# A change to a kernel

A Trainium2 kernel in Tile. Each change is traced through the code before it is run; then its result is given, and at the end why.

## The inputs

From the reference program:

~~~python
D_MODEL = 1024
BATCH = 1
SEQ = 1024
DEPTH = 1
DEC_BATCH = 1
DEC_SEQ = 32
PAST_LEN = 256
CHUNK = 64
N_HEADS = 8
HEAD_DIM = 64
SB_WIDTH = N_HEADS * HEAD_DIM
CONV_WIDTH = 512
CONV_K = 3
PLE_DIM = 256
D_FF = 4 * D_MODEL
Q_BLOCK = 128
EPS = 1e-6
SPLITS = tuple(int(s) for s in np.cumsum([SB_WIDTH, SB_WIDTH, SB_WIDTH, CONV_WIDTH, CONV_WIDTH, CONV_WIDTH, D_MODEL]))
N_PROJ = 3 * SB_WIDTH + 3 * CONV_WIDTH + 2 * D_MODEL
kernel_name = "stick_breaking_shortconv_griffin_step"
_drawn_inputs = setup_inputs
def setup_inputs(seed: int = 0) -> dict:
    key = jax.random.key(seed)
    ks = jax.random.split(key, 24)
    f32 = jnp.float32
    n = lambda k, shape, s: jax.random.normal(k, shape, f32) * s
    return {
        "x_prompt": n(ks[0], (BATCH, SEQ, D_MODEL), 1.0),
        "x_sample": n(ks[1], (DEC_BATCH, DEC_SEQ, D_MODEL), 1.0),
        "p_prompt": n(ks[2], (DEPTH, BATCH, SEQ, PLE_DIM), 1.0),
        "p_sample": n(ks[3], (DEPTH, DEC_BATCH, DEC_SEQ, PLE_DIM), 1.0),
        "cache_k": n(ks[4], (DEPTH, DEC_BATCH, PAST_LEN, N_HEADS, HEAD_DIM), 1.0),
        "cache_v": n(ks[5], (DEPTH, DEC_BATCH, PAST_LEN, N_HEADS, HEAD_DIM), 1.0),
        "cache_conv": n(ks[6], (DEPTH, DEC_BATCH, CONV_K - 1, CONV_WIDTH), 1.0),
        "g_mix": 1.0 + n(ks[7], (DEPTH, D_MODEL), 0.02),
        "w_in": n(ks[8], (DEPTH, D_MODEL, N_PROJ), D_MODEL ** -0.5),
        "conv_w": n(ks[9], (DEPTH, CONV_K, CONV_WIDTH), CONV_K ** -0.5),
        "w_attn_out": n(ks[10], (DEPTH, SB_WIDTH, D_MODEL), SB_WIDTH ** -0.5),
        "w_conv_out": n(ks[11], (DEPTH, CONV_WIDTH, D_MODEL), CONV_WIDTH ** -0.5),
        "w_o": n(ks[12], (DEPTH, D_MODEL, D_MODEL), D_MODEL ** -0.5),
        "g_ffn": 1.0 + n(ks[13], (DEPTH, D_MODEL), 0.02),
        "w_up": n(ks[14], (DEPTH, D_MODEL, D_FF), D_MODEL ** -0.5),
        "w_down": n(ks[15], (DEPTH, D_FF, D_MODEL), D_FF ** -0.5),
        "g_ple": 1.0 + n(ks[16], (DEPTH, D_MODEL), 0.02),
        "w_ple_gate": n(ks[17], (DEPTH, D_MODEL, D_MODEL), D_MODEL ** -0.5),
        "w_ple": n(ks[18], (DEPTH, PLE_DIM, D_MODEL), PLE_DIM ** -0.5),
        "g_final": 1.0 + n(ks[19], (D_MODEL,), 0.02),
    }
def setup_inputs(seed=0):
    import zlib
    import numpy as np
    out = dict(_drawn_inputs(seed))
    spreads = {}
    factors = {'g_ffn': 3.448, 'g_ple': 8.0, 'g_final': 2.839}
    for name, (base, spread) in spreads.items():
        noise = np.random.default_rng([zlib.crc32(name.encode()), seed]).standard_normal(out[name].shape)
        drawn = base * np.exp(spread * noise) if base else spread * noise
        out[name] = __import__('jax').numpy.asarray(drawn.astype(out[name].dtype))
    for name, factor in factors.items():
        out[name] = (out[name] * factor).astype(out[name].dtype)
    return out
~~~

## The kernel

This version passes the check below. Parts that the changes do not touch are left out, as marked.

~~~python
from contextlib import ExitStack
from functools import partial
import concourse.bass as bass
import concourse.tile as tile
from concourse import mybir
from concourse.masks import make_identity
from concourse._compat import with_exitstack
F32 = mybir.dt.float32
F32R = mybir.dt.float32r
AF = mybir.ActivationFunctionType
ALU = mybir.AluOpType
PSUM = bass.MemoryType.PSUM
P = 128
D = 1024
KD = D // P
SEQ = 1024
DEC = 32
T = SEQ + DEC
TT = T // 3
NTT = 3
PAST = 256
NH = 8
HD = 64
SB = 512
CW = 512
PLE = 256
DFF = 4096
NSET_ = DFF // (2 * P)
EPS = 1e-6
HALVES = ("B11", "B21", "B22", "T1", "T2", "T3", "T4")
NBUF = 34
RB = 4
# ... lines 33 to 41 stand in the diff
ORDER = "LSAFBFG"
START = 2.5
MM = {mybir.EngineType.Activation, mybir.EngineType.PE, mybir.EngineType.DVE, mybir.EngineType.Pool}
@with_exitstack
def tile_step(
    ctx: ExitStack,
    tc: tile.TileContext,
    xf, xr_, pT, ckT, cache_v, vecs,
    w_in, w_attn_out, w_conv_out, w_o, w_up, w_down, w_ple_gate, w_ple,
    y_main, y_last, k_out, v_out, v_sample, conv_out,
):
    nc = tc.nc
    cpool = ctx.enter_context(tc.tile_pool(name="cpool", bufs=1))
    bpool = ctx.enter_context(tc.tile_pool(name="bpool", bufs=NBUF))
    wraw = ctx.enter_context(tc.tile_pool(name="wraw", bufs=RB))
    wsp = ctx.enter_context(tc.tile_pool(name="wsp", bufs=2))
    dpool = ctx.enter_context(tc.tile_pool(name="dpool", bufs=1, space=bass.MemoryType.DRAM))
    def blk(name, dt=F32, shape=None):
        return bpool.tile(shape or [P, T], dt, tag="B", name=name)
    ts = [slice(t * TT, (t + 1) * TT) for t in range(NTT)]
    ident = cpool.tile([P, P], F32, name="ident")
    make_identity(nc, ident)
    ones = cpool.tile([P, P], F32, name="ones")
    nc.vector.memset(ones, 1.0)
    eps_t = cpool.tile([P, 1], F32, name="eps_t")
    nc.vector.memset(eps_t, EPS)
    keep = cpool.tile([P, DEC], F32, name="keep")
    drop = cpool.tile([P, DEC], F32, name="drop")
    for m_, a_, b_ in ((keep, 1.0, 0.0), (drop, 0.0, 1.0)):
        nc.gpsimd.memset(m_, a_)
        for p_ in range(4):
            r_ = m_[32 * p_ : 32 * p_ + 32, :]
            nc.gpsimd.affine_select(
                r_, r_, pattern=[[-1, DEC]], compare_op=ALU.is_gt, fill=b_, base=0, channel_multiplier=1
            )
    vecT = cpool.tile([P, 52], F32, name="vecT")
    nc.scalar.dma_start(vecT, vecs)
    gmix, gffn, gple, gfin = (vecT[:, 8 * j : 8 * j + 8] for j in range(4))
    cwT = vecT[:, 32:44]
    ccT = vecT[:, 44:52]
    def raw_w(w, n, kb, name):
        raw = wraw.tile([P, kb, P], F32, tag="raw", name=f"raw_{name}")
        nc.sync.dma_start(raw, w[n])
        return raw
    def load_w(w, n, kb, name, raw=None):
# ... lines 87 to 91 left out
        nc.vector.tensor_tensor(lo, raw, hi.bitcast(F32), op=ALU.subtract)
        return hi, lo
    def gemm(ps, w, c0, xh, xl, cols, order=None):
# ... lines 95 to 98 left out
            nc.tensor.matmul(ps, wh, xh[k][:, cols], start=(k == order[0]), stop=False)
            nc.tensor.matmul(ps, wh, xl[k][:, cols], start=False, stop=False)
            nc.tensor.matmul(ps, wl, xh[k][:, cols], start=False, stop=(k == order[-1]))
    def split(src, name):
        h = blk(f"{name}h", F32R)
        l = blk(f"{name}l", F32R)
        nc.scalar.copy(h, src)
        nc.vector.tensor_tensor(l, src, h.bitcast(F32), op=ALU.subtract)
        return h, l
    TH = T // 2
    TQ = TH // 2
    halves = [slice(0, TH), slice(TH, T)]
    quarters = [slice(t * TQ, (t + 1) * TQ) for t in range(4)]
    oper = {k: [None] * 4 for k in ("B11", "B12", "B21", "B22", "T1", "T2", "T3", "T4")}
    add, sub = ALU.add, ALU.subtract
    dve, pool = nc.vector.tensor_tensor, nc.gpsimd.tensor_tensor
    raws, ws, side = {}, {}, []
    wpool, pools, turn = [None], [], [0]
    spare_ps = []
    def group(name, n=TT):
        if spare_ps:
            return spare_ps.pop(0)[:, :n]
        p_ = pools[turn[0] % len(pools)]
        turn[0] += 1
        return p_.tile([P, 384], F32, tag="g", name=name)[:, :n]
    def operand(k, j):
        oper[k][j] = d = blk(f"{k}_{j}", F32R, [P, 2, TH])
        return d
    def mix(out, a, g, b, op):
        nc.vector.scalar_tensor_tensor(out, a, g, b, op0=ALU.mult, op1=op)
    def part_t(k, j, src):
        d = operand(k, j)
        nc.scalar.copy(d[:, 0, :], src)
        dve(d[:, 1, :], src, d[:, 0, :].bitcast(F32), op=sub)
    def half_w(src, name):
        h = wpool[0].tile([P, 4, P], F32R, tag="sh", name=f"sh{name}", bufs=SHB)
        nc.scalar.copy(h, src)
        l = wpool[0].tile([P, 4, P], F32R, tag="sl", name=f"sl{name}", bufs=SHB)
        dve(l, src, h.bitcast(F32), op=sub)
        return h, l
    def even_odd(w):
        return [tuple(x[:, i::2, :] for x in w) for i in range(2)]
    def fetch_pair(s_, w, n):
        raws[s_] = [raw_w(w, i, KD, f"{s_}_{i - n}") for i in (n, n + 1)]
# ... lines 143 to 151 stand in the diff
            w.update(zip(("A11", "A12"), even_odd(load_w(None, 0, KD, f"{s_}", raw=r1))))
# ... lines 153 to 162 stand in the diff
            if g is not first or s_ not in held_p:
                steps.setdefault(n, []).append(g)
        for n in range(max(at) + 1):
            for f in steps.get(n, ()):
                f()
            yield
    held_p, c11 = {}, {}
    early_raw, early_w = {}, {}
    def early_fetch(s_, w, n):
        early_raw[s_] = raw_w(w, n, KD, f"e{s_}")
    def early_split(s_):
        early_w[s_] = even_odd(load_w(None, 0, KD, f"e{s_}", raw=early_raw.pop(s_)))
    def early_first(s_, t):
        p_ = early_ps[s_, t] = products(f"e{s_}_{t}", ((early_w[s_][0], "B11"),), quarters[t])
        nc.scalar.copy(held_p[s_][:, quarters[t]], p_)
    def early_second(s_, t):
        p_ = early_ps.pop((s_, t))
        products("", ((early_w[s_][1], "B21"),), quarters[t], p_)
        return p_
    early_ps = {}
    def products(name, terms, c, p_=None, ks=range(4), first=None, last=True):
        new = p_ is None if first is None else first
        if p_ is None:
            p_ = group(f"ps_{name}", TQ)
        n = 0
        for (wh, wl), b in terms:
            for k in ks:
                o, z = oper[b][k], last and n == len(ks) * len(terms) - 1
                on = dict(skip_group_check=not (new and last))
                nc.tensor.matmul(p_, wh[:, k, :], o[:, 0, c], start=new and n == 0, stop=False, **on)
                nc.tensor.matmul(p_, wh[:, k, :], o[:, 1, c], start=False, stop=False, **on)
                nc.tensor.matmul(p_, wl[:, k, :], o[:, 0, c], start=False, stop=z, **on)
                n += 1
        return p_
    def seven(s_, m1, m2, last, after=None):
        after = after or {}
        w = ws.pop(s_)
        u2, s5 = ([wpool[0].tile([P, TQ], F32, tag=k, name=f"{k}_{s_}{t}") for t in range(2)] for k in ("u2", "s5"))
        q = [(t, quarters[t], quarters[2 + t]) for t in range(2)]
        x, z = [None] * 2, [None] * 2
        def product(a, b, t, on=None):
            return products(f"{a}{s_}_{t}", ((w[a], b),), quarters[t], on)
        def done(k):
            after.get(k, int)()
        if s_ in held_p:
# ... lines 208 to 212 left out
            for t, a, b in q:
                x[t] = product("S2", "T2", t)
                nc.scalar.copy(u2[t], x[t])
                dve(s5[t], s5[t], p1[t], op=sub)
                yield
        else:
# ... lines 219 to 231 left out
            for t, a, b in q:
                dve(m1[:, a], product("A12", "B21", t), p1[t], op=add)
                yield
            done("11")
        for t, a, b in q:
            product("S3", "T3", t, x[t])
            if s_ in held_p:
                dve(u2[t], u2[t], p1[t], op=add)
            dve(m2[:, b], x[t], s5[t], op=sub)
            yield
        done("22")
        for t, a, b in q:
            product("S4", "B22", t, z[t])
            dve(m1[:, b], u2[t], z[t], op=sub)
            yield
        done("12")
        for t, a, b in q:
            product("A22", "T4", t, x[t])
            if s_ in held_p:
                dve(m2[:, a], x[t], p1[t], op=add)
                last(m2, a)
            else:
                last(m2, a, x[t])
            yield
            if t == 0:
                done("near")
        held_p.pop(s_, None)
        done("21")
    def after(n, *gens):
        for _ in range(n):
            yield
        for g in gens:
            yield from g
    def call(f, *a):
        f(*a)
        yield
    def run(body):
        for _ in body:
            for g in list(side):
                if next(g, g) is g:
                    side.remove(g)
# ... lines 273 to 309 left out
    def parts_x(h, c, fs=(0, 2, 4, 6, 1, 3, 5, 7)):
        for f in fs:
# ... lines 312 to 316 left out
            mix(d[:, 1, c], src, g, d[:, 0, c].bitcast(F32), sub)
    def sums_x():
        x = [dict(x11=xw[0][j][:, 0, :], x21=xw[0][j][:, 1, :], x12=xw[1][j][:, 0, :], x22=xw[1][j][:, 1, :]) for j in range(4)]
        g = [(gmix[:, 2 * j : 2 * j + 1], gmix[:, 2 * j + 1 : 2 * j + 2]) for j in range(4)]
        def scaled_t3(j):
            nc.scalar.activation(x[j]["x12"], x[j]["x12"], AF.Copy, scale=g[j][0])
            mix(x[j]["x22"], x[j]["x22"], g[j][1], x[j]["x12"], sub)
        def t1(j):
            mix(x[j]["x12"], x[j]["x11"], g[j][0], x[j]["x12"], sub)
        def t2(j):
            mix(x[j]["x11"], x[j]["x11"], g[j][0], x[j]["x22"], add)
        def t4(j):
            mix(x[j]["x21"], x[j]["x21"], g[j][1], x[j]["x11"], sub)
# ... lines 330 to 335 left out
        near, far = (0, 1), (2, 3)
        each(scaled_t3, near)
# ... lines 338 to 341 left out
        for k in ("T1", "T3"):
            parts(k, near)
# ... lines 344 to 347 left out
        yield
        yield
        parts("T2", near)
        each(t4, near)
        yield
        parts("T2", far)
        each(t4, far)
        for i in range(3):
            load_rows(i)
        yield
        parts("T4", near)
        yield
        parts("T4", far)
    def spread(r9, dst, q0):
        w = min(3 * P, T - q0 * P)
        pr = tps.tile([P, 512], F32, tag="tp", name="pr")
        for i in range(q0, q0 + 3):
            n = P if i < 8 else DEC
            dg = cpool.tile([P, P], F32, tag="dg", name="dg", bufs=3)
            nc.vector.tensor_scalar(dg, ident, r9[:, i : i + 1], None, op0=ALU.mult)
            nc.tensor.matmul(pr[:, (i - q0) * P : (i - q0) * P + n], ones, dg[:, :n], start=True, stop=True)
        if dst is not None:
            nc.scalar.copy(dst[:, q0 * P : q0 * P + w], pr[:, :w])
        return pr[:, :w]
    def stats_x():
        nc.vector.memset(ssq, 1.0)
        for i in range(9):
            n = P if i < 8 else DEC
            r = rows[i % 3][:n, :]
            nc.scalar.activation(r, r, AF.Square, accum_out=ssq[:n, i : i + 1])
            if i < 6:
                load_rows(i + 3)
            for _ in range(3 if i in (2, 5) else 1):
                yield
        nc.scalar.activation(rst, ssq, AF.Sqrt, bias=eps_t, scale=1.0 / D)
        nc.vector.reciprocal(rst, rst)
        for _ in range(3):
            yield
        for q0 in (0, 3, 6):
            spread(rst, rs, q0)
    gd = dpool.tile([16, P, T], F32, name="gd")
    NSET = DFF // (2 * P)
    NCH = 2
    NP_ = NSET // NCH
    md_ = {(k, c): dpool.tile([NP_, P, T // 2], F32, name=f"md{k}{c}") for k in HALVES for c in range(NCH)}
    def md(k, s_):
        return md_[k, s_ // NP_][s_ % NP_]
    xd = dpool.tile([KD, P, T], F32, name="xd")
    xe = dpool.tile([KD, P, T], F32, name="xe")
    td = [dpool.tile([KD // 2, P, T // 2], F32, name=f"td{k}") for k in range(4)]
    qd = dpool.tile([4, P, 2, SEQ], F32, name="qd")
    kd = dpool.tile([4, 2, P, SEQ], F32, name="kd")
    vd = dpool.tile([4, 2, P, 8 * P], F32, name="vd")
    cvd = dpool.tile([4, 2, P, T], F32, name="cvd")
    ed = dpool.tile([KD, P, T], F32, name="ed")
    oT = []
    ch, cl = [], []
    st, cst = {}, {}
    qsT, ksT, vsT = ([cpool.tile(sh, F32, name=f"{nm}s{p}") for p in range(4)] for nm, sh in (("q", [P, DEC]), ("k", [P, DEC]), ("v", [P, P])))
    for p_ in range(4):
        nc.gpsimd.memset(vsT[p_], 0.0)
    vlast = cpool.tile([64, 4, 2, 4], F32, name="vlast")
    def feed(units):
        got = {}
        def fetch(upto):
            for i in range(len(units)):
                if i <= upto and i not in got:
                    got[i] = units[i][0]()
        fetch(1)
        w = units[0][1](got[0])
        yield
        for i, (_, _, body, (at, ahead), then) in enumerate(units):
            it, n, last = body(w), 0, i + 1 == len(units)
            while True:
                if n == at:
                    fetch(i + ahead)
                if n == then and not last:
                    w = units[i + 1][1](got[i + 1])
                size = next(it, it)
                if size is it:
                    break
                n += 1
                yield size
    def scaled(m, by=None):
        if by is None:
            dve(m, m, rs, op=ALU.mult)
        else:
            nc.vector.scalar_tensor_tensor(m, m, by, rs, op0=ALU.mult, op1=ALU.mult)
    def keys_or_queries(nm, p, m):
        scaled(m, HD**-0.5 if nm == "q" else None)
        yield
        yield
        d = [qd[p, :, i, :] if nm == "q" else kd[p, i] for i in range(2)]
# ... lines 441 to 444 left out
        if nm == "k":
            nc.sync.dma_start(k_out[p], m)
            for _ in range(4):
# ... lines 448 to 450 left out
        dve(l.bitcast(F32R), l, h.bitcast(F32), op=sub)
        nc.sync.dma_start(d[1], l)
        yield
    def values(p, m):
        scaled(m)
        for _ in range(3):
# ... lines 457 to 460 left out
        dve(dv[:, 1:], m[:, : SEQ - 1], m[:, 1:SEQ], op=sub)
# ... lines 462 to 470 left out
        for q0 in (0, 4):
            pt = tps.tile([P, 4, P], F32, tag="tp", name=f"pt_v{p}_{q0}")
            for i in range(4):
                nc.tensor.transpose(pt[:, i, :], dv[:, (q0 + i) * P : (q0 + i + 1) * P], ident)
            for j in range(2):
                h, src = vs[j][:, q0 : q0 + 4, 0:64], pt[:, :, 64 * j : 64 * j + 64]
                nc.scalar.copy(h, src)
                dve(vs[j][:, q0 : q0 + 4, 64:128], src, h.bitcast(F32), op=sub)
# ... lines 479 to 481 left out
    def conv_in(nb, m):
# ... lines 483 to 488 left out
        nc.sync.dma_start(conv_out[nb, 1], u[:, T - 2 :])
# ... lines 490 to 498 left out
        mix(y[:, 1:], u[:, : T - 1], w1, y[:, 1:], add)
        nc.vector.tensor_scalar(s, e[:, 0:2], w0, None, op0=ALU.mult)
        mix(s, e[:, 1:3], w1, s, add)
        yield
        mix(y[:, 2:], u[:, : T - 2], w0, y[:, 2:], add)
        mix(y[:, SEQ : SEQ + 2], e[:, 2:4], w2, s, add)
        yield
    def conv_gate(nb, m):
# ... lines 507 to 509 left out
        for _ in range(3):
# ... lines 511 to 515 left out
        dve(m.bitcast(F32R), m, h.bitcast(F32), op=sub)
# ... lines 517 to 525 left out
    def follow(nm, n, ms, wait=0):
        gens = []
        for p, m in zip((n, n + 1), ms):
# ... lines 529 to 532 left out
            elif nm == "cc":
                cst["cc", p] = m
                gens.append(call(scaled, m))
            else:
                gens.append({"cx": conv_in, "cb": conv_gate, "g": gate_done}[nm](p, m))
        side.extend([after(wait, gens[0]), after(wait + {"v": 6, "cx": 8, "cb": 7, "g": 3}.get(nm, 1), gens[1])])
    def first_gates():
# ... lines 540 to 548 left out
        for n, (s_, i, t) in enumerate(order):
# ... lines 550 to 564 left out
            if n == 4:
                side.append(sums_x())
            elif n in (6, 7):
                prepare_plain("i1", n - 6)
            elif n == 8:
                fetch_in(2)
                side.append(prepare("i2"))
# ... lines 572 to 574 left out
    def second_parts(a):
# ... lines 576 to 578 left out
        for _ in range(4):
            yield
        for i in range(2):
# ... lines 582 to 584 left out
            mix(d[:, 1, :], r[:, i, :], g, d[:, 0, :].bitcast(F32), sub)
# ... lines 586 to 588 left out
    def gate_group(n, w, sg, t):
        ps, q = group(f"ps_g{n}_{t}", TQ), quarters[t % 2]
# ... lines 591 to 608 left out
    def put(gen, size, count):
        plan.extend([(size, partial(next, gen, None))] * count)
# ... lines 611 to 620 left out
    def plan_gates(ns):
        for n in ns[:-2]:
            i = len(plan)
            hook(i - 32, partial(gate_fetch, n))
            hook(i - 12, partial(gate_split, n))
            for t in range(4):
                put(gate_pieces(n, t), 0.25, 4)
            hook(len(plan), partial(gate_store, n))
        i = len(plan)
        for n in ns[-2:]:
            hook(i - 32, partial(gate_fetch, n))
        hook(i - 12, partial(gate_split, ns[-2]))
        hook(i + 2, partial(gate_split, ns[-1]))
        for c in range(2):
            for j, n in enumerate(ns[-2:]):
                for t in (2 * c, 2 * c + 1):
                    put(gate_pieces(n, t), 0.25, 4)
                    if c:
                        hook(len(plan), partial(p_split, 2 * j + t - 2), partial(conv_part, 2 * j + t - 2))
                if c:
                    hook(len(plan), partial(gate_store, n))
# ... lines 642 to 648 left out
    def p_split(i):
# ... lines 650 to 654 left out
        dve(pl[f][:, c], praw[f][:, c], ph[f][:, c].bitcast(F32), op=sub)
    ew = {}
    def embed_fetch(g):
        raw = ew[g] = wraw.tile([P, 8, P], F32, tag="raw", name=f"raw_pw{g}")
# ... lines 659 to 682 left out
    live = {}
# ... lines 684 to 705 left out
        live[p, j, i] = r, L
# ... lines 707 to 722 left out
    def flip(p, j, i):
        nm = f"{p}{j}{i}"
        r, _ = live.pop((p, j, i))
        c, u = i // 2, i % 2
        if u == 0:
            live["A"] = [[None, None], [None, None]]
            for s_ in range(2):
# ... lines 730 to 732 left out
                for hl in range(2):
                    if nblk == 4:
                        a = blk(f"at{nm}{hl}{s_}", F32R, [P, 4, 256])
                    else:
                        a = apool.tile([P, 2, 256], F32R, tag="A2", name=f"at{nm}{hl}{s_}", bufs=2)
# ... lines 738 to 756 left out
    def gather(p, j, c):
# ... lines 758 to 775 left out
        pending.append(partial(nc.vector.scalar_tensor_tensor, out, av[0:64, :], end, lo, op0=add, op1=add))
# ... lines 777 to 780 left out
    def conv_part(i):
        for j, to in enumerate((ch, cl)):
# ... lines 783 to 785 left out
    full = [slice(0, T)]
# ... lines 787 to 799 left out
    def branch_low(b):
        nm, n = b
        lo = wsp.tile([P, 4, P], F32R, tag="wlo", name=f"wlo_o{nm}{n}")
        dve(lo, fetched[b][0], made[b].bitcast(F32), op=sub)
# ... lines 804 to 815 left out
    def branch_group(b, t):
# ... lines 817 to 819 left out
        made[b, t] = ps = group(f"ps_o{nm}{n}_{t}")
# ... lines 821 to 824 left out
    def merge_add(n, c):
        dve(mg[n][:, c], mg[n][:, c], fetched["a", n][1][:, c], op=add)
# ... lines 827 to 831 left out
    def merge_low(n, c):
        dve(ml[n][:, c], mg[n][:, c], mh[n][:, c].bitcast(F32), op=sub)
# ... lines 834 to 839 left out
    def conv_low(n):
        w = cw[n]
        dve(w[:, 1], fetched["c", n][0], w[:, 0].bitcast(F32), op=sub)
# ... lines 843 to 845 left out
    def conv_pieces(n):
        w = cw.pop(n)
        for c in ts:
            ps = group(f"ps_oc{n}_{c.start}")
# ... lines 850 to 856 left out
    def plan_rest():
# ... lines 858 to 861 left out
        hook(i0 - 40, partial(embed_fetch, 0), partial(embed_fetch, 1))
        hook(i0 - 6, partial(embed_split, 0))
        hook(i0 + 2, partial(embed_split, 1))
        while ne < e_ or nc_ < c_:
# ... lines 866 to 868 left out
            else:
                n = nc_ // 12
                if nc_ % 12 == 0:
                    i = len(plan)
                    hook(i - 28, partial(branch_fetch, ("c", n)))
                    hook(i - 9, partial(conv_high, n))
                    hook(i - 7, partial(conv_low, n))
                    hook(i - 5, partial(conv_gates, n))
                put(cs[n][1], 0.165, 1)
                nc_ += 1
    SEQ_B = [("c", CFILL)]
# ... lines 880 to 889 left out
    def branches():
        seq = SEQ_B
        for i, b in enumerate(seq):
            prev, nxt = seq[i - 1] if i else None, seq[i + 1] if i + 1 < len(seq) else None
            if i + 2 < len(seq):
                branch_fetch(seq[i + 2])
            else:
                wo_fetch(i + 2 - len(seq))
# ... lines 898 to 943 left out
    total = sum(size for size, _ in plan)
# ... lines 945 to 965 left out
    with tc.manual_schedule(engines=MM):
        nc.scalar.preload_act_table_set("sqrt_and_others")
        run(first_gates())
        for s_ in range(2, len(SETS)):
            nm, n = SETS[s_]
            if s_ == 2:
                side.append(after(1, stats_x()))
            elif s_ == 4:
                nc.scalar.preload_act_table_set("sigmoid_and_others")
            if s_ + 1 < len(SETS):
                side.append(prepare(f"i{s_ + 1}", AT_IN))
            else:
                side.extend([after(4, second_parts(0)), after(6, second_parts(1)), after(4, call(hooks_to, -20)), after(10, call(hooks_to, 0))])
            if s_ + 2 < len(SETS):
                side.append(after(5, call(fetch_in, s_ + 2)))
            m = blk(f"m1_i{s_}"), blk(f"m2_i{s_}")
            run(seven(f"i{s_}", *m, copy_of))
# ... lines 983 to 989 left out
        while side:
# ... lines 991 to 1000 left out
    def samples():
# ... lines 1002 to 1008 left out
        s, r = blk("ss", F32, [P, 2, LK]), blk("sr", F32, [P, 2, LK])
# ... lines 1010 to 1019 left out
        for j in range(2):
            pt = turned([P, 4, P], f"pas{j}")
            for a, (s0, n) in enumerate(((0, P), (P, P), (PAST, DEC))):
                nc.tensor.transpose(pt[:n, a, :], s[:, j, s0 : s0 + n], ident)
            at = blk(f"ats{j}", F32, [P, 3, P])
            nc.gpsimd.memset(at[:, 2, :], 0.0)
            nc.scalar.copy(at[:, 0:2, :], pt[:, 0:2, :])
            nc.scalar.copy(at[:DEC, 2, :], pt[:DEC, 2, :])
            ats.append(at)
# ... lines 1029 to 1045 left out
    splits = {}
    for p in range(3):
        for i in range(4):
            splits.setdefault(LAST - 21 + 4 * p + i, []).append((p, slice(264 * i, 264 * i + 264)))
    def spare(n):
        scan, turn, held, new = blocks_at(n - 1), blocks_at(n - 2), blocks_at(n - 3), blocks_at(n)
# ... lines 1052 to 1055 left out
        u += 0.42 * len(splits.get(n - 1, ()))
        return u / 2.93
    def shares():
        base = [spare(n) + 0.25 * (n < 2) for n in range(LAST + 2)]
        lo, hi = -2.0, 2.0
        for _ in range(50):
# ... lines 1062 to 1072 left out
    def split_high(p, c):
# ... lines 1074 to 1077 left out
        split_low.append(partial(dve, ol[p][:, c], oT[p][:, c], oh[p][:, c].bitcast(F32), op=sub))
    with tc.manual_schedule(engines=MM):
        queries(0, 0, 0)
        queries(0, 0, 1)
        for i, m in enumerate(last_m[1]):
            nc.sync.dma_start(gd[last_m[0] + i], m)
        for n in range(LAST + 3):
# ... lines 1085 to 1089 left out
            if n < LAST:
                i = steps[n][2]
                if i % 2 == 0 and n + 4 < LAST:
                    p_, j_, i_ = steps[n + 4]
                    queries(p_, j_, i_ // 2)
                if i == 2 and n + 8 < LAST:
                    keys_values(*steps[n + 8][:2])
            for op in ORDER:
# ... lines 1098 to 1109 left out
                elif op == "F" and n < LAST + 2:
                    done_f += 1
                    fill(share[n] + (share[n + 1] - share[n]) * done_f / nf)
                    if done_f == 1 and n in SAMPLE_AT:
                        next(sample, None)
                elif op == "G" and n >= 3 and steps[n - 3][2] % 2 == 1:
                    p, j, i_ = steps[n - 3]
                    gather(p, j, i_ // 2)
                elif op in "AB" and 2 <= n <= LAST + 1:
                    if op == "A":
                        parts = flip(*steps[n - 2])
                    next(parts, None)
            for p, c in splits.get(n, ()):
# ... lines 1123 to 1130 left out
        split_high(3, slice(768, T))
# ... lines 1132 to 1135 left out
    fpool = wpool[0] = c_mlp.enter_context(tc.tile_pool(name="fpool", bufs=2))
    pools[:] = [gps, gps2, gps2]
    turn[0] = 0
    def row_rms(src, r9, blocks, name, square=False):
        ps = tps.tile([P, 512], F32, tag="tp", name=f"ps_{name}")
        for i in blocks:
            m = P if i < 8 else DEC
            nc.tensor.matmul(ps[:m, i : i + 1], src[:, i * P : i * P + m], ones[:, 0:1], start=True, stop=True)
        b0, b1 = blocks[0], min(8, blocks[-1] + 1)
        for m, a, b in ((P, b0, b1), (DEC, 8, blocks[-1] + 1)):
            if a >= b:
                continue
            if square:
                nc.vector.tensor_scalar(r9[:m, a:b], ps[:m, a:b], 1.0 / D, EPS, op0=ALU.mult, op1=ALU.add)
# ... lines 1150 to 1159 left out
    ssq1 = blk("ssq1")
# ... lines 1161 to 1169 left out
    def sums(j, e, o):
# ... lines 1171 to 1176 left out
        mix(t2, x22, go, t1, ALU.add)
# ... lines 1178 to 1181 left out
    def fetch_t(j, pair):
# ... lines 1183 to 1186 left out
        raw_t[j].update({f"T{2 * pair + i + 1}": t_[:, i, :] for i in range(2)})
    def part_raw(k, j):
        part_t(k, j, raw_t[j][k])
    def fetch_up(s_):
# ... lines 1191 to 1202 left out
    def wo_low(n):
        raw, hi = wo[n]
        lo = wsp.tile([P, KD, P], F32R, tag="wlo", name=f"wlo_wo{n}")
        dve(lo, raw, hi.bitcast(F32), op=sub)
        wo[n] = hi, lo
    def wo_group(n, t, ks, ps=None):
        if ps is None:
            ps = wo[n, t] = group(f"ps_wo{n}_{t}")
# ... lines 1211 to 1215 left out
    def wo_post(n, t):
        dve(xs[n][:, ts[t]], wo.pop((n, t)), xs[n][:, ts[t]], op=add)
    def wo_after(n):
        x1.append(xs[n])
        nc.sync.dma_start(xd[n], xs[n])
        operands(n)
        q = ssq1 if n == 0 else blk(f"sq{n}")
        nc.scalar.square(q, xs[n])
        if n:
            (dve if n == KD - 1 else pool)(ssq1, ssq1, q, op=add)
    def wo_sums(n):
        if n % 2 and n < KD - 1:
            for k, src in sums(n // 2, x1[n - 1], x1[n]).items():
                nc.sync.dma_start(td["T1 T2 T3 T4".split().index(k)][n // 2], src)
    def output_projection():
        for n in range(KD):
            if n + 2 < KD:
                wo_fetch(n + 2)
            else:
                early_up(n + 2 - KD)
            if n + 1 < KD:
                wo_high(n + 1)
            else:
                early_split("u0")
            if n == 0:
                branch_post(("a", KD - 1), 2)
                for t in range(NTT):
                    wo_group(0, t, range(KD - 1))
                merge_add(KD - 1, ts[2])
                merge_high(KD - 1, ts[2])
                merge_low(KD - 1, ts[2])
                wo_low(1)
                for t in range(NTT):
                    wo_group(0, t, [KD - 1], wo[0, t])
                    wo_post(0, t)
                continue
            wo_group(n, 0, range(KD))
            if n > 1:
                wo_post(n - 1, 2)
            if n + 1 < KD:
                wo_low(n + 1)
            wo_after(n - 1)
            wo_group(n, 1, range(KD))
            wo_post(n, 0)
            wo_sums(n - 1)
# ... lines 1261 to 1266 stand in the diff
        rs2 = blk("rs2")
        for c in ts:
            ps = tps.tile([P, 512], F32, tag="tp", name=f"ps_ms{c.start}")[:, :TT]
            nc.tensor.matmul(ps, ones, ssq1[:, c], start=True, stop=True)
            nc.vector.tensor_scalar(rs2[:, c], ps, 1.0 / D, EPS, op0=ALU.mult, op1=ALU.add)
            yield
            yield
        for i in range(0, T, 132):
            nc.vector.reciprocal(rs2[:, i : i + 132], rs2[:, i : i + 132])
            yield
    bh, bl = [None] * KD, [None] * KD
    def relu2(m, c, src=None):
        nc.scalar.activation(m[:, c], m[:, c] if src is None else src, AF.Relu)
    def square(m, c):
        nc.scalar.square(m[:, c], m[:, c])
    def mid_sums(s_, m1, m2):
        a, b = halves
        ta, tb = blk(f"ta{s_}", F32, [P, 2, TH]), blk(f"tb{s_}", F32, [P, 2, TH])
        dve(ta[:, 0, :], m1[:, a], m1[:, b], op=sub)
        nc.sync.dma_start(md("T1", s_), ta[:, 0, :])
        dve(m1[:, b], m2[:, b], m1[:, b], op=sub)
        nc.sync.dma_start(md("T3", s_), m1[:, b])
        dve(ta[:, 1, :], m1[:, b], m1[:, a], op=add)
        nc.sync.dma_start(md("T2", s_), ta[:, 1, :])
        yield
        dve(tb[:, 0, :], m2[:, a], ta[:, 1, :], op=sub)
# ... lines 1293 to 1299 stand in the diff
                if i % 2 == 0:
                    pair, out = (blk(f"{c}{i}", F32, [P, 2, TH]) for c in ("pe", "ce"))
                held_p[s_], c11[i] = pair[:, i % 2, :], out[:, i % 2, :]
            for t in range(2):
                if k == "P":
                    early_first(s_, t)
# ... lines 1306 to 1312 stand in the diff
                nc.scalar.square(c11[i], c11[i])
                nc.sync.dma_start(md("B11", i), c11.pop(i))
    def up_set(s_):
        m1, m2 = blk(f"m1_{s_}"), blk(f"m2_{s_}")
        if s_ < NEARLY:
            nc.sync.dma_start(m1[:, halves[0]], md("B11", s_))
        sums_ = mid_sums(s_, m1, m2)
        def done(m, i, c, key):
            square(m, halves[c])
            nc.sync.dma_start(md(key, s_), m[:, halves[c]])
        def c11():
            relu2(m1, halves[0])
            done(m1, 0, 0, "B11")
        def c22():
            relu2(m2, halves[1])
            done(m2, 1, 1, "B22")
        def c12():
            relu2(m1, halves[1])
# ... lines 1331 to 1338 stand in the diff
    )
    ND = NCH * 7 * 4
    dws, opd, mraw, sw, dt_ = {}, {}, {}, {}, {}
    def unit(u):
        c, r = divmod(u, 28)
        i, n2 = divmod(r, 4)
        return c, i, n2
    def quarter_w(to, a, b, c, n2):
        n = 2 * n2 + a
        nc.sync.dma_start(to, w_down[n, b][:, c * NP_ : (c + 1) * NP_, :])
    def fetch_w(u):
        c, i, n2 = unit(u)
        k = SEVEN[i][0]
        raw = dws[u] = wraw.tile([P, NP_, P], F32, tag="raw", name=f"raw_dn{u}")
        a, b = {"P2": (0, 1), "P5": (1, 1), "P4": (1, 1), "P3": (0, 1)}.get(k, (0, 0))
        quarter_w(raw, a, b, c, n2)
        if k == "P5":
            sw[n2] = swp.tile([P, T], F32, tag="sw", name=f"sw{u}")
            quarter_w(sw[n2][:, : NP_ * P].rearrange("p (k n) -> p k n", n=P), 1, 0, c, n2)
        elif k == "P7":
            dws[u] = raw, wraw.tile([P, NP_, P], F32, tag="raw", name=f"raw_dn{u}b")
            quarter_w(dws[u][1], 1, 0, c, n2)
    def sum_w(u):
        c, i, n2 = unit(u)
        k, raw = SEVEN[i][0], dws[u]
        if k in ("P1", "P4", "P2"):
            return
        s = sw[n2][:, : NP_ * P].rearrange("p (k n) -> p k n", n=P)
        if k == "P7":
            dve(raw[0], raw[0], raw[1], op=sub)
            dws[u] = raw[0]
        elif k == "P3":
            dve(raw, s, raw, op=sub)
        else:
            dve(s, s, raw, op=add if k == "P5" else sub)
            dws[u] = s
    def high_w(u):
        hi = wsp.tile([P, NP_, P], F32R, tag="whi", name=f"whi_dn{u}")
        nc.scalar.copy(hi, dws[u])
        dws[u] = dws[u], hi
    def low_w(u):
        raw, hi = dws[u]
        lo = wsp.tile([P, NP_, P], F32R, tag="wlo", name=f"wlo_dn{u}")
        dve(lo, raw, hi.bitcast(F32), op=sub)
# ... lines 1383 to 1394 left out
    def low_mid(v):
        l = blk(f"fl{v}", F32R, [P, 2, TH])
        dve(l, mraw.pop(v), opd[v].bitcast(F32), op=sub)
# ... lines 1398 to 1406 left out
    def settle(n=1):
        for _ in range(min(n, len(later))):
# ... lines 1409 to 1418 left out
    def into_x(c, n, h, src, e):
        (dve if c == NCH - 1 else pool)(src, src, rs2[:, halves[h]], op=ALU.mult)
        def whole():
            dve(e, e, src, op=add)
            if c < NCH - 1:
                nc.sync.dma_start(xe[n][:, halves[h]], e)
            else:
                q = dp.tile([P, TH], F32, tag="q", name=f"q{n}{h}", bufs=2)
                nc.scalar.square(q, e)
                later.insert(0, partial(squares, n, h, q))
        later.append(whole)
    seen = {}
    def squares(n, h, q):
        if not seen:
            seen["ssq2"] = blk("ssq2")
        s2 = seen["ssq2"][:, halves[h]]
        if h in seen:
            dve(s2, s2, q, op=add)
        else:
            nc.vector.tensor_copy(s2, q)
        seen[h] = True
    def norm_late(n, c):
# ... lines 1441 to 1445 left out
        mix(bl[n][:, c], x_, g, bh[n][:, c].bitcast(F32), sub)
    def down_unit(u):
# ... lines 1448 to 1452 left out
        ends = {"P2": (0, 0), "P7": (1, 1), "P4": (1, 0), "P3": (0, 1)}.get(k)
        if ends:
            n, h = 2 * n2 + ends[0], ends[1]
# ... lines 1456 to 1462 left out
        for t in range(2):
            ps = group(f"ps_dn{u}_{t}", TQ)
# ... lines 1465 to 1472 left out
            elif k in ("P2", "P6"):
                dve(d[:, q], ps, held("b1", n2)[:, q], op=add)
            elif k == "P7":
                b6 = held("b6", n2)[:, q]
                dve(d[:, q], ps, held("b5", n2)[:, q], op=add)
                dve(b6, ps, b6, op=add)
            elif k == "P4":
                dve(d[:, q], ps, d[:, q], op=add)
            else:
                dve(d[:, q], d[:, q], ps, op=sub)
            yield
        if k == "P6":
            b5 = held("b5", n2)
            later.append(partial(dve, b5, d, b5, op=sub))
        if ends:
            into_x(c, n, h, d, e)
    tt = [slice(0, 384), slice(384, 768), slice(768, T)]
    PASSES = ((0, 1, 2, 3, 4, 5, 6, 7), (6, 7, 0, 1, 2, 3, 4, 5), (4, 5, 1, 2, 3, 0, 6, 7))
    todo = [(t, n) for t, ns in enumerate(PASSES) for n in ns]
# ... lines 1492 to 1498 left out
    LW = T - 2 * 3 * P
# ... lines 1500 to 1514 left out
    def ple_low(i):
        hi, lo = pws[SPLITS[i][1]]
        dve(lo, praws.pop(i), hi.bitcast(F32), op=sub)
    def embedding(u):
        if u < len(todo):
            t, n = todo[u]
            e = ems[u] = swp.tile([P, T], F32, tag="sw", name=f"em{u}")
# ... lines 1522 to 1534 left out
    def post_b(u):
# ... lines 1536 to 1538 left out
        pool(xx, xx, g, op=add)
    def post_c(u, by=pool):
# ... lines 1541 to 1544 left out
        else:
            q = tile_g(f"pq{u}", t)
            nc.scalar.square(q, xx)
            by(ssq, ssq, q, op=add)
# ... lines 1549 to 1559 left out
    def everywhere(dst, q0):
        w = min(3 * P, T - q0 * P)
        pr = tps.tile([P, 512], F32, tag="tp", name="pr")
        for i, dg in zip(range(q0, q0 + 3), seen["dg"]):
            n = P if i < 8 else DEC
            nc.tensor.matmul(pr[:, (i - q0) * P : (i - q0) * P + n], ones, dg[:, :n], start=True, stop=True)
        nc.scalar.copy(dst[:, q0 * P : q0 * P + w], pr[:, :w])
    def rows_into(ps, src, first, last):
        for i in range(3):
            nc.tensor.matmul(
                ps[:LB, i : i + 1], src[:, i * LB : (i + 1) * LB], ones[:, 0:1], start=first and i == 0, stop=last and i == 2,
                skip_group_check=True,
            )
    def last_rows(ps):
# ... lines 1574 to 1577 left out
        for i in range(3):
# ... lines 1579 to 1583 left out
            nc.tensor.matmul(pr[:, i * LB : (i + 1) * LB], ones[:LB, :], dg[:LB, :LB], start=True, stop=True)
        return pr
    def busy(n):
        ps = tps.tile([P, 512], F32, tag="tp", name="ps_busy")
        for _ in range(n):
            nc.tensor.matmul(ps[:, :P], ones, ones, start=True, stop=True)
    def finish(u):
# ... lines 1591 to 1599 left out
        dve(xx, xx, g_, op=add)
        q = tile_g("ql", 2)
        dve(q, xx, xx, op=ALU.mult)
        ps = tps.tile([P, 512], F32, tag="tp", name="ps_last")
# ... lines 1604 to 1613 left out
        tiles = {}
        for n0, bs in ((0, (1, 2, 3)), (4, POOL_Y), (3, (0, 6, 7))):
            tiles[n0] = y = blk(f"yl{n0}", F32, [P, 3, LW])
            for j, i in enumerate(bs):
# ... lines 1618 to 1622 left out
                else:
                    nc.vector.scalar_tensor_tensor(o, xi, gfin[:, i : i + 1], pr, op0=ALU.mult, op1=ALU.mult)
        nc.sync.dma_start(y_last[:, 0:3, :], tiles[0])
        nc.sync.dma_start(y_last[:, 3:5, :], tiles[4][:, :2, :])
        nc.scalar.dma_start(y_last[:, 5:7, :], tiles[3][:, :2, :])
        nc.sync.dma_start(y_last[:, 7:8, :], tiles[3][:, 2:, :])
    def ple_step(u, split, more=(), turn_=None):
        embedding(u + 1)
        if split is not None:
            ple_fetch(split + 2)
            ple_high(split)
        gate_of(u)
        if turn_:
            diagonals(*turn_)
        posts = POSTS.get(u, (u - 1,))
        if u < 3:
            posts = ()
        for v in posts:
            post_a(v)
        if split is not None:
            ple_low(split)
        for f in more:
            f()
        for v in posts:
            post_b(v)
        for v in CLOSE.get(u, (u - 2,) if u > 6 else ()):
            post_c(v)
    POSTS = {3: (0,), 4: (1, 2), 5: (3, 4), 6: (5,)}
    CLOSE = {4: (0,), 5: (1, 2), 6: (3, 4), 7: (5,)}
    with tc.manual_schedule(engines=MM):
        branches()
        output_projection()
    with tc.manual_schedule(engines=MM):
        def all_t():
            o, e = x1[-1], x1[-2]
            raw_t[KD // 2 - 1] = sums(KD // 2 - 1, e, o)
            yield
            for i, k in enumerate(("T1", "T2", "T3", "T4")):
                for j in (3, 0, 1, 2):
                    part_raw(k, j)
                    if i == 1 and j < 3:
                        fetch_t(j, 1)
                    yield
        for j in range(KD // 2 - 1):
# ... lines 1667 to 1681 stand in the diff
                side.append(after(8, call(fetch_mids, 4, 6), call(high_w, 0), call(low_w, 0), call(fetch_w, 2)))
            run(up_set(s_))
        while side:
            run(range(1))
        c_mlp.close()
        swp = ctx.enter_context(tc.tile_pool(name="swp", bufs=4))
        c_down = ExitStack()
        dp = c_down.enter_context(tc.tile_pool(name="dp", bufs=1))
        x1 += [None] * KD
        LASTP = ND - 4
        for u in range(ND):
            v = u + 4
            if u + 1 < ND:
                high_w(u + 1)
            else:
                ple_high(0)
            if v < ND:
                high_mid(v)
            if u + 2 < ND:
                sum_w(u + 2)
            if u + 1 < ND:
                low_w(u + 1)
            else:
                ple_low(0)
            body = down_unit(u)
            if u + 3 < ND:
                fetch_w(u + 3)
            else:
                ple_fetch(u + 3 - ND)
            if v + 2 < ND:
                fetch_mid(v + 2)
            if u in (LASTP - 14, LASTP - 12):
                later.append(partial(norm_late, (u - LASTP + 14), halves[0]))
            elif u == LASTP:
                nc.scalar.preload_act_table_set("sqrt_and_others")
                later.extend(partial(norm_late, n, halves[0]) for n in (1, 3, 5, 7, 4))
                seen["rs3"], seen["ssq3"] = blk("rs3"), blk("ssq3")
            settle(1 + (u >= LASTP) + (u >= LASTP + 2))
            next(body)
            if v < ND:
                low_mid(v)
            settle(1 + (u >= LASTP))
            for _ in body:
                pass
# ... lines 1726 to 1733 left out
        ple_step(0, 1, (partial(settle, 2),))
        row_rms(seen["ssq2"], r9, range(3), "n2a")
        ple_step(1, 2, (partial(settle, 9), partial(norm_late, 1, far)), (r9, 0))
        everywhere(seen["rs3"], 0)
        ple_step(2, 3, (partial(norm_late, 3, far), partial(norm_late, 5, far)))
# ... lines 1739 to 1742 left out
        ple_step(3, 4, (partial(norm_late, 7, far), partial(norm_late, 0, far)))
        ple_step(4, 5, (partial(norm_late, 2, far),))
        ple_step(5, 6, (partial(norm_late, 4, far),))
        ple_step(6, 7, (partial(norm_late, 6, far),), (r9, 3))
# ... lines 1747 to 1752 left out
        for u in range(8, 24):
            more = []
            for i in {20: (4,), 21: (5,), 22: (1, 2), 23: (3,)}.get(u, ()):
                xi = x1[i][:, lr]
                more.append(partial(nc.scalar.activation, xi, xi, AF.Copy, scale=gfin[:, i : i + 1]))
            for _ in range(1 if u < 19 else 2):
# ... lines 1759 to 1765 left out
            elif u in (12, 19):
                everywhere(seen["rsf"], 3 * t)
                ys.extend(partial(put_y, n, t) for n in range(KD))
        finish(23)
def kernel(**inputs):
# ... lines 1771 to 1778 left out
    def by_feature(v):
        return v.reshape(-1, P).T
# ... lines 1781 to 1783 left out
    data = {
        "xf": x.T.reshape(KD, P, T),
        "xr_": x,
        "pT": p.T.reshape(2, P, T),
# ... lines 1788 to 1797 left out
    outs = {
        "y_main": (KD, P, 2 * 3 * P),
        "y_last": (P, KD, T - 2 * 3 * P),
        "k_out": (4, P, T),
# ... lines 1802 to 1818 left out
    y = _np.concatenate([o["y_main"].reshape(D, -1), o["y_last"].transpose(1, 0, 2)[[5, 0, 1, 2, 3, 4, 6, 7]].reshape(D, -1)], axis=1).T
    k = o["k_out"].reshape(SB, T).T
    v = o["v_out"].reshape(SB, SEQ).T
# ... lines 1822 to 1829 left out
~~~

## The check

Each version is built for the chip and then run in the instruction-level simulator with its race detector on. The run must end, and the outputs must be finite and agree with the reference within bounds. A version can fail by a data race, a semaphore race, a deadlock, NaN or inf, wrong values, a read of memory that it has not written, or a refusal by the build. The simulator fills memory that was never written with NaN and refuses most reads of bytes that still belong to an earlier tile. Tile gives a tile its slot at its first write; tiles of one tag take their slots in the order in which the code first writes them, while other ready work may be reordered; a deadlock over slots is found when the kernel is built.

## Change 1, to the kernel above

~~~diff
--- before.py
+++ after.py
@@ -33,9 +33,8 @@
 EB = 4
 POOL_Y = (4, 5)
 SHB = 4
-AT1 = (5, 4, 6, 8, 10, 12)
+AT1 = (10, 4, 5, 7, 9, 12)
 NEARLY = 4
-AT2 = (4, 6, 8, 10, 12, 15)
 AT_IN = (4, 8, 10, 12, 14, 18)
 READY = (8, 9, 10, 11, 12, 13)
 CFILL = 4
@@ -143,9 +142,10 @@
     def prepare_plain(s_, i):
         w = load_w(None, 0, KD, f"{s_}_{i}", raw=raws[s_][i])
         ws.setdefault(s_, {}).update(zip(("A21", "A22") if i else ("A11", "A12"), even_odd(w)))
-    def prepare(s_, at=(6, 8, 10, 12, 14, 18)):
+    def prepare(s_, at=(6, 8, 10, 12, 14, 18), by=None):
         r1, r2 = raws.pop(s_)
         a11, a12, a21, a22 = r1[:, 0::2, :], r1[:, 1::2, :], r2[:, 0::2, :], r2[:, 1::2, :]
+        by = by or pool
         s2, s3, s4 = (wpool[0].tile([P, 4, P], F32, tag="s", name=f"s{i}_{s_}", bufs=3) for i in (2, 3, 4))
         w = ws[s_] = {}
         def first():
@@ -153,10 +153,10 @@
         def part(k, src):
             w[k] = half_w(src, f"{k}_{s_}")
         steps = {
-            0: [partial(pool, s3, a11, a21, op=sub)],
-            1: [partial(pool, a21, a21, a22, op=add)],
-            2: [partial(pool, s2, a21, a11, op=sub)],
-            3: [partial(pool, s4, s2, a12, op=sub)],
+            0: [partial(by, s3, a11, a21, op=sub)],
+            1: [partial(by, a21, a21, a22, op=add)],
+            2: [partial(by, s2, a21, a11, op=sub)],
+            3: [partial(by, s4, s2, a12, op=sub)],
         }
         parts = [partial(part, k, x) for k, x in (("S1", a21), ("S2", s2), ("S3", s3), ("S4", s4), ("A22", a22))]
         for n, g in zip(at, [first] + parts):
@@ -1261,6 +1261,7 @@
             wo_group(n, 2, range(KD))
             wo_post(n, 1)
         wo_post(KD - 1, 2)
+        early_split("u1")
         wo_after(KD - 1)
     def mean_squares():
         nonlocal rs2
@@ -1293,7 +1294,7 @@
         nc.sync.dma_start(md("T4", s_), tb[:, 0, :])
     def up_early():
         order = [("P", 0), ("P", 1), ("C", 0), ("C", 1), ("P", 2), ("C", 2), ("P", 3), ("C", 3)]
-        splits = {("P", 0): 1, ("C", 1): 2, ("P", 2): 3}
+        splits = {("C", 0): 2, ("C", 1): 3}
         for k, i in order:
             s_ = f"u{i}"
             if k == "P":
@@ -1306,7 +1307,7 @@
                 else:
                     p_ = early_second(s_, t)
                     relu2(c11[i], quarters[t], p_)
-                if t == 0 and (k, i) in splits:
+                if t == 1 and (k, i) in splits:
                     early_split(f"u{splits[k, i]}")
                 yield
             if k == "C":
@@ -1331,8 +1332,15 @@
             square(m1, halves[1])
         def c21():
             done(m2, 1, 0, "B21")
-            next(sums_, None)
-        return seven(f"u{s_}", m1, m2, relu2, {"11": c11, "22": c22, "12": c12, "near": partial(next, sums_), "21": c21})
+            if s_ < NEARLY:
+                next(sums_)
+                side.append(after(1, sums_))
+            else:
+                next(sums_, None)
+        ends = {"11": c11, "22": c22, "12": c12, "21": c21}
+        if s_ >= NEARLY:
+            ends["near"] = partial(next, sums_)
+        return seven(f"u{s_}", m1, m2, relu2, ends)
     SEVEN = (
         ("P1", "A11", "B11"), ("P2", "A12", "B21"), ("P5", "S1", "T1"), ("P6", "S2", "T2"),
         ("P7", "S3", "T3"), ("P4", "A22", "T4"), ("P3", "S4", "B22"),
@@ -1667,15 +1675,16 @@
             fetch_t(j, 0)
         early_up(2)
         early_up(3)
-        side += [all_t(), after(1, call(fetch_up, 0)), after(3, prepare("u0", AT1)), after(7, call(fetch_up, 1))]
+        seq = [4, 0, 5, 1, 6, 2, 7, 3] + list(range(8, NSET))
+        side += [all_t(), after(1, call(fetch_up, seq[0])), after(3, prepare(f"u{seq[0]}", AT1, dve)), after(7, call(fetch_up, seq[1]))]
         run(up_early())
         x1.clear()
-        side.append(after(14, mean_squares()))
-        for s_ in range(NSET):
-            if s_ + 1 < NSET:
-                side.append(prepare(f"u{s_ + 1}", AT2) if s_ + 1 < NEARLY else prepare(f"u{s_ + 1}"))
-            if s_ + 2 < NSET:
-                side.append(after(5, call(fetch_up, s_ + 2)))
+        side.append(after(110, mean_squares()))
+        for i_, s_ in enumerate(seq):
+            if i_ + 1 < NSET:
+                side.append(prepare(f"u{seq[i_ + 1]}", by=dve if seq[i_ + 1] < NEARLY else None))
+            if i_ + 2 < NSET:
+                side.append(after(5, call(fetch_up, seq[i_ + 2])))
             if s_ == NSET - 1:
                 side.append(after(1, call(fetch_w, 0), call(fetch_mids, 0, 4), call(fetch_w, 1)))
                 side.extend(after(5 + 2 * v, call(high_mid, v), call(low_mid, v)) for v in range(4))
~~~

### Trace

1. The hunks, in order.
 - Constants: `AT1` becomes (10, 4, 5, 7, 9, 12) and `AT2` goes.
 - `prepare` gains `by`, the engine that writes s3, a21, s2 and s4 (tag "s", bufs=3).
 - `output_projection` gains `early_split("u1")` just before its last call, `wo_after(KD - 1)` (whi/wlo, two slots each).
 - `up_early`: u2 is split at C0 and u3 at C1, both after t == 1.
 - `up_set`: sets below `NEARLY` run the first part of `mid_sums` at "21" and push the second to `side`. The others keep "near".
 - Main loop: the order is 4,0,5,1,6,2,7,3,8..15. Sets 0..3 are prepared with `by=dve`, and `mean_squares` starts after 110.

2. Is a wsp slot overwritten too early? With two slots, u0 follows wo6 and u1 follows wo7. `early_split("u1")` comes after `wo_group(n, 2, range(KD))` for n=7. u2 takes u0's slot after C0 t=1, its last product. u3 takes u1's after C1 t=1. P2 follows, so its weights exist. u4 is not in `held_p`, so `first` runs. `after(3, ...)` puts prepare's n at round 4+n, so n=10 is round 14, while u2's last product is in round 12. This closes.

3. Are the raw slots (RB=4) sound? Early u0..u3 fill four. u4's pair at round 2 follows the splits of u0 and u1. The pair for u0 at round 8 follows u3's split, which the body emits before its eighth yield. In the body of u4 the pair for u5 comes at round 6, after u4's A22 at up_early round 16. This closes.

4. How long are the bodies? The held branch prints two yields each for S2, S3, S4 and A22, making 8. S1 lies in the left-out lines 208 to 212; a five-line block with one loop over `q` gives 2 more, 10 in all. The other branch prints 8 (A12, S3, S4, A22). A11, S1 and S2 in lines 219 to 231 give 6 more, 14 in all. The loop constant agrees: four pairs of 14+10 are 96, and one further body gives 110, exactly `after(110, ...)`. These counts are inferred, since the lines are left out.

5. Does tag "sh"/"sl" (SHB=4) stall u4's preparation? A22 is the fifth tile, emitted at round 16, and waits for PE to finish S1 of u4. PE first needs A11 (split in round 14) and T1 (parts in rounds 2..5). The early PSUM groups are drained by copies or relus emitted earlier. If S1 follows A11 directly, PE reaches it without a later ACT or DVE instruction. That order is in left-out lines; nothing printed contradicts it.

6. B slots (34): seven operand kinds times four are 28. With ssq1, pe0 and pe2 that is 31, plus m1, m2 and ta makes 34. The second part of `mid_sums` reads only m2 and ta, so tb can use m1's slot. At round 111 pe0 and pe2 are gone, so rs2 fits beside ssq1. For a held set, tb is written in round 2 of the next body, before that body's m1 is first written at A12. This closes. `next(sums_)` before `after(1, sums_)` also runs the two parts in order.

7. Does moving the sums to DVE create a wait on itself through tag "s"? Operands are F32 SBUF views, legal on DVE. Each prepare first writes s3 at n=0, s2 at n=2 and s4 at n=3, so it takes all three slots by n=3. The last readers are `half_w` of S2 at `at[2]`, S3 at `at[3]` and S4 at `at[4]`. Each is `nc.scalar.copy(h, src)` followed by `dve(l, src, h.bitcast(F32), op=sub)`. The last reader is therefore on DVE.

8. First trip, i_=0: u4 was prepared with `AT1` and its S4 came at n=9, so all three slots are released before u0's n=0. This closes.

9. Second trip, i_=1, body u0, 10 rounds: prepare(u5) on pool runs n=0..9. The older prepare(u0) is at n=14 in round 1, and its S4 split is emitted before u5's n=0 because it stands earlier in `side`. This closes.

10. Third trip, i_=2, body u5. prepare(u5) continues at n=10 and prepare("u1", by=dve) starts at n=0.
 - Round 1: u5 n=10 reads s2(u5), its last reader; u1 n=0 writes s3(u1) into that slot.
 - Round 2: u1 n=1 works in place on a21.
 - Round 3: u5 n=12 reads s3(u5); u1 n=2 writes s2(u1) into that slot.
 - Round 4: u5 n=13 has no step; u1 n=3 is `partial(by, s4, s2, a12, op=sub)` on DVE. It needs a third slot, and the only remaining one holds s4(u5).
 - Round 5: u5 n=14 runs S4, whose `dve(l, src, ...)` is the last read of s4(u5).

11. Can DVE take the round-5 read first? Both instructions are in `tc.manual_schedule(engines=MM)`, and MM contains `EngineType.DVE`, so the written order holds there. The Trainium skill's PSUM page calls the VectorE queue strict FIFO. The write of s4(u1) waits for the release of s4(u5), which needs a DVE read standing behind it. That is a cycle. Under the old code the write was on pool, which could wait while DVE went on to the read, so a short held body before an ordinary set did no harm.

12. Could another count save it? One extra round in the held body would place S4 at round 4, ahead of u1's step in `side`. A loop over `q` with a yield adds an even number. Step 4's total of exactly 110 supports 10. The same pattern repeats for u2 behind u6 and u3 behind u7. The deferred sums, raw slots and wsp splits add no separate fault.

13. Ranking: the self-wait of DVE on tag "s" between s4(u1) and the split of s4(u5) holds on every schedule that keeps DVE's order, and comes before any output. The remaining doubt is in the left-out yields. The forecast is a slot deadlock found when the kernel is built.

Verdict before the run: it deadlocks (chance of passing: 13 in 100).

### Result

The version deadlocked.

~~~text
DeadlockException: Deadlock detected!
Tile raw_u6_1_10313 (needed by I-10314, InstDMACopy from kernel.py::83) is waiting for a slot of tag 'raw' of pool 'wraw' (bufs=4); all of that tag's slots are held by raw_u1_0_10119, raw_u1_1_10121, raw_u5_1_9871, raw_u6_0_10311.
Tile s4_u1_10228 (needed by I-10280, InstTensorTensor from kernel.py::167) is waiting for a slot of tag 's' of pool 'fpool' (bufs=3); all of that tag's slots are held by s2_u1_10226, s3_u1_10227, s4_u5_10038.
If the tiles on a line above must be live at the same time, raise bufs= for their tag or give some of them another tag.
  line 1824, in kernel: with _tile.TileContext(nc) as tc:
~~~

## Trying a fix

Step 10 found this fault and step 11 its cycle: s4_u1, a DVE write, finds the three slots held by s2_u1, s3_u1 and s4_u5, whose last DVE read is one round behind. raw_u6_1 waits as a consequence: raw_u5_1 awaits the A22 split at n=18, farther behind on DVE.

~~~diff
--- before.py
+++ after.py
@@ -1683,5 +1683,5 @@
         for i_, s_ in enumerate(seq):
             if i_ + 1 < NSET:
-                side.append(prepare(f"u{seq[i_ + 1]}", by=dve if seq[i_ + 1] < NEARLY else None))
+                side.append(prepare(f"u{seq[i_ + 1]}", (6, 8, 10, 12, 13 if s_ < NEARLY else 14, 18), dve if seq[i_ + 1] < NEARLY else None))
             if i_ + 2 < NSET:
                 side.append(after(5, call(fetch_up, seq[i_ + 2])))
~~~

A set prepared during a ten-round held body now splits S4 at n=13, in round 4 of its own body and ahead of the next set's n=3, because it stands earlier in side. The same holds for u6 and u7. Its sh/sl slot comes from the previous set's A22, whose products are already emitted. No space is added. The margin is nil, and a later B-slot or raw fault may have been hidden. Chance of passing: 77 in 100.

The patched version passed the check.

The run confirms that the patch cures the cycle and that no B-slot or raw fault stood behind it; the patched version was not run on a chip. It keeps every part of the change and gives up one round of distance before the S4 split. The condition `s_ < NEARLY` also moves u8's split, which needs no mending, since u9 is prepared on pool. The ten rounds rest on left-out lines, though the holders in the message fit only that count.

## Why change 1 failed

A slot of tag `s` is freed by its last reader, the `dve(l, src, h.bitcast(F32), op=sub)` of `half_w`. Under `manual_schedule(engines=MM)` a DVE write that waits for such a slot must stand behind that read in the written order. The rule comes from the code, and the message's holders confirm it. Before the change the write stood on pool, where a wait left DVE free to go on to the read.

On a chip. The build stops while the instructions are being ordered, so no program exists and nothing reaches a chip.

The trace in hindsight. The forecast was right. Step 10 decided it, with step 11 closing the cycle; both hold. Steps 4, 5 and 12 rested on left-out lines: the 10 rounds of a held body were inferred, and the message fits them, since an 11th round would put the u5 read ahead of u1's write in round 4. The failing build came past the slot waits of steps 2 and 3 and stopped before `rs2` of step 6 was placed, and nothing of it was simulated; the patched version passed with those parts of the change unaltered. The `raw` wait was not foreseen as a second line, but it hangs on the same stalled DVE. The repeats for u2 behind u6 and u3 behind u7 were not reached by the failing build; the patched version moves the S4 split of u6 and u7 as it does that of u5.

To carry over. When slot writes move to an engine that also performs the last read of those slots, under a fixed order, count rounds across each preceding body, the shortest first, and check that each such read is written before the next write of that slot.
